# A change to a kernel

A Trainium2 kernel in raw Bass. Each change is traced through the code before it is run; then its result is given, and at the end why.

## The inputs

From the reference program:

~~~python
D_MODEL = 1024
BATCH = 1
SEQ = 1024
DEPTH = 1
DEC_BATCH = 8
DEC_SEQ = 4
PAST_LEN = 1024
PAGE_SIZE = 128
NSA_HEADS = 8
NSA_GROUPS = 2
NSA_HPG = NSA_HEADS // NSA_GROUPS
HEAD_DIM = 64
CMP_STRIDE = 16
CMP_LEN = 2 * CMP_STRIDE
CMP_HID = HEAD_DIM
SLC_BLOCK = 64
N_SEL = 16
WINDOW = 512
Q_BLOCK = 128
GLA_HEADS = 4
GLA_DK = 64
GLA_DV = 128
GLA_GATE_RANK = 16
GLA_TAU = 16.0
GLA_CHUNK = 64
D_FF = -(-8 * D_MODEL // (3 * 256)) * 256
EPS = 1e-6
NSA_Q = NSA_HEADS * HEAD_DIM
NSA_KV = 2 * NSA_GROUPS * HEAD_DIM
NSA_GATE = 3 * NSA_HEADS
GLA_QK = GLA_HEADS * GLA_DK
GLA_V = GLA_HEADS * GLA_DV
SPLIT_SIZES = (NSA_Q, NSA_KV, NSA_KV, NSA_KV, NSA_GATE, GLA_QK, GLA_QK, GLA_V, GLA_GATE_RANK, GLA_V, 2 * D_MODEL)
SPLIT_POINTS = tuple(int(s) for s in np.cumsum(SPLIT_SIZES)[:-1])
D_IN = sum(SPLIT_SIZES)
kernel_name = 'hybrid_nsa_gla_adaln_decoder_step'
~~~

The reference program's inputs, by name, type and shape:

~~~text
x_prompt: float32 [1, 1024, 1024]
x_sample: float32 [8, 4, 1024]
cache_cmp_kv: float32 [1, 80, 128, 2, 2, 64]
cache_slc_kv: float32 [1, 80, 128, 2, 2, 64]
state_win_kv: float32 [1, 8, 512, 2, 2, 64]
state_gla: float32 [1, 8, 4, 64, 128]
page_table: int32 [8, 8]
c_prompt: float32 [1, 1024]
c_sample: float32 [8, 1024]
w_ada: float32 [1, 1024, 6144]
b_ada: float32 [1, 6144]
g_pre_mix: float32 [1, 1024]
g_post_mix: float32 [1, 1024]
w_in: float32 [1, 1024, 4904]
cmp_w1_k: float32 [1, 2048, 64]
cmp_b1_k: float32 [1, 64]
cmp_w2_k: float32 [1, 64, 64]
cmp_pe_k: float32 [1, 32, 64]
cmp_w1_v: float32 [1, 2048, 64]
cmp_b1_v: float32 [1, 64]
cmp_w2_v: float32 [1, 64, 64]
cmp_pe_v: float32 [1, 32, 64]
w_gla_a2: float32 [1, 16, 256]
b_gla_a: float32 [1, 256]
gla_norm_g: float32 [1, 128]
w_nsa_o: float32 [1, 512, 1024]
w_gla_o: float32 [1, 512, 1024]
w_out: float32 [1, 1024, 1024]
g_pre_ffn: float32 [1, 1024]
g_post_ffn: float32 [1, 1024]
w_ff_gate: float32 [1, 1024, 2816]
w_ff_up: float32 [1, 1024, 2816]
w_ff_down: float32 [1, 2816, 1024]
~~~

## The kernel

This version passes the check below. Parts that the changes do not touch are left out, as marked.

~~~python
from contextlib import ExitStack
import numpy as np
import concourse.bacc as bacc
import concourse.bass as bass
from concourse import mybir
from concourse.bass_utils import run_bass_kernel_spmd
F32 = mybir.dt.float32
I32 = mybir.dt.int32
ALU = mybir.AluOpType
ACT = mybir.ActivationFunctionType
X = mybir.AxisListType.X
P = 128
D = 1024
KD = D // P
SEQ = 1024
QT = SEQ // P
NB = 8
DS = 4
ST = NB * DS
T = SEQ + ST
TT = QT + 1
# ... lines 22 to 26 left out
WIN = 512
# ... lines 28 to 32 left out
GH = 4
# ... lines 34 to 40 left out
CL = 32
# ... lines 42 to 60 left out
V_BADA, V_GPRE, V_GPOST, V_GPRE2, V_GPOST2, V_GNORM, V_B1K, V_B1V, V_N = 0, 48, 56, 64, 72, 80, 81, 82, 83
# ... lines 62 to 66 left out
def allocate(nc, ctx):
# ... lines 68 to 71 left out
    def sem(name):
        return nc.alloc_semaphore(name)
    m.sb, m.sem = sb, sem
    m.ps = ctx.enter_context(nc.psum_tensor("ps", [P, 8, 512], F32))
    m.ring = sb("ring", [P, SLOTS, KD, P])
    m.hT = sb("hT", [P, KD, T])
# ... lines 78 to 85 left out
    m.work = m.big[:, at[4]:at[5]]
# ... lines 87 to 91 left out
    m.vecT = sb("vecT", [P, V_N])
    m.peT = sb("peT", [P, 64])
# ... lines 94 to 101 left out
    m.cbias = sb("compress_bias", [P, 2])
# ... lines 103 to 110 left out
    m.w_in = [sem(f"weights_in_slot{i}") for i in range(SLOTS)]
    m.w_used = sem("weight_units_used")
    m.loads = [0] * SLOTS
    m.used = 0
    return m
def w_block(w, col, rows=D, n=P):
    return w.rearrange("(k p) n -> p k n", p=P)[:, :rows // P, col:col + n]
def dyn_block(w, unit):
    return w.rearrange("(k p) n -> p k n", p=P)[:, :, bass.ds(unit * P, P)]
def product(pe, out, w, rhs, first=True, last=True):
    nk = w.shape[1]
    for k in range(nk):
        ins = pe.matmul(out, w[:, k, :], rhs(k), start=first and k == 0, stop=last and k == nk - 1)
    return ins
def load_page(sp, m, I, cache, batch, j, out, done):
    page = sp.value_load(m.pt[0:1, bass.ds(batch * NPAGE + j, 1)], min_val=0, max_val=m.n_pool - 1)
    src = I[cache][0].rearrange("n t a g d -> n t (a g d)")[bass.ds(page, 1)]
    sp.dma_start(out, src.rearrange("o t c -> t (o c)")).then_inc(done, 16)
EARLY = 16
LATER = 48 - EARLY
def load_ada_unit(e, m, I, unit, slot, done):
    e.dma_start(m.ring[:, slot], dyn_block(I["w_ada"][0], unit)).then_inc(done, 16)
def modulation(m, dve, sums, a, b, step):
    def col(v, n=8):
        return m.vecT[:, v:v + n].unsqueeze(2).to_broadcast([P, n, NCOND])
    dve.tensor_tensor(m.modT[:, a:b, :], sums.rearrange("p (u c) -> p u c", c=NCOND),
                      col(V_BADA + a, b - a), ALU.add).then_inc(step, 1)
    dve.wait_ge(step, 1)
    n = 1
    for sec, g, plus in ((SC1, V_GPRE, 1.0), (GA1, V_GPOST, 0.0), (SC2, V_GPRE2, 1.0), (GA2, V_GPOST2, 0.0)):
        if a <= sec < b:
            v = m.modT[:, sec:sec + 8, :]
            dve.scalar_tensor_tensor(out=v, in0=v, scalar=plus, in1=col(g), op0=ALU.add, op1=ALU.mult).then_inc(step, 1)
            n += 1
    dve.wait_ge(step, n)
def first_layer_in_ring(m):
    return m.ring[:, 0:4].rearrange("p s k n -> p (s k n)").rearrange("p (t h) -> p t h", h=P)
def load_first_layer(sp, w, to, g, done):
    r = slice(64 * g, 64 * g + 64)
    sp.dma_start(to[r, :, r], w[0].rearrange("(t d) h -> d t h", d=HD)).then_inc(done, 16)
def gelu_act(act, sums, x, u, bias, r, cmp_mm, g_act, g_dve):
    act.wait_ge(cmp_mm, r + 1)
    act.activation(x, sums, ACT.Identity, bias=bias).then_inc(g_act, 1)
    act.wait_ge(g_dve, 4 * r + 3 if isinstance(r, int) else r * 4 + 3)
    act.activation(u, u, ACT.Tanh, scale=0.7978845608028654).then_inc(g_act, 1)
def gelu_dve(dve, x, u, h, r, g_act, g_dve):
    dve.wait_ge(g_act, r * 2 + 1)
    dve.tensor_tensor(u, x, x, ALU.mult).then_inc(g_dve, 1)
    dve.wait_ge(g_dve, r * 4 + 1)
    dve.tensor_scalar(u, u, 0.044715, 1.0, ALU.mult, ALU.add).then_inc(g_dve, 1)
    dve.wait_ge(g_dve, r * 4 + 2)
    dve.tensor_tensor(u, u, x, ALU.mult).then_inc(g_dve, 1)
    dve.wait_ge(g_act, r * 2 + 2)
    dve.scalar_tensor_tensor(out=h, in0=u, scalar=1.0, in1=x, op0=ALU.add, op1=ALU.mult).then_inc(g_dve, 1)
def stage_prepare(m, I, O):
    nc, ps = m.nc, m.ps
    xs = m.zT[:, 0:9, 0:D]
    rows = m.work[:, 0:P]
    pes = m.work[0:64, P:2 * P]
    cr = m.work[0:NCOND, 1024:2048]
    junk = m.work[:, 2400:2400 + D]
    ss, ms, rec, rstd = (m.work[:, 3432 + 16 * i:3432 + 16 * i + TT] for i in range(4))
    og = m.oglaT[:, :, :].rearrange("p a b -> p (a b)")
    w1 = [a[:, 0:4096].rearrange("p (t h) -> p t h", h=P) for a in (m.vgf, m.tail)]
    pages = [a.rearrange("p (j c) -> p j c", c=2 * GD) for a in
             (m.tail[:, 4096:6144], m.midw[:, 9 * T - Z_QG * T:9 * T - Z_QG * T + 2048])]
    kt = og[:, 0:2048].rearrange("p (t b n) -> p t b n", t=CS, b=2)
    x, u, h = (og[:, 2048 + P * i:2048 + P * i + 2 * 63].rearrange("p (b n) -> p b n", b=2) for i in range(3))
    vec_in, c_in, x_in = m.sem("vectors_in"), m.sem("conditions_in"), m.sem("x_in")
    id0, rows_T, rows_out = m.sem("ident_ready"), m.sem("rows_transposed"), m.sem("row_columns_ready")
    mod_step = m.sem("modulation_steps")
    sq_done, ms_done, sqrt_done, xn_done = (m.sem("squares_done"), m.sem("mean_square_steps"), m.sem("rstd_ready"),
                                            [m.sem("even_x_scaled"), m.sem("odd_x_scaled")])
    xT_done, ev_act, ev_dve = m.sem("x_tiles_transposed"), m.sem("h_written_by_act"), m.sem("h_written_by_dve")
    w_set = [m.sem("key_diagonals_zeroed"), m.sem("value_diagonals_zeroed")]
    w_ok = m.sem("compress_weights_in")
    pt_in, pages_in = m.sem("page_table_in"), [m.sem(f"past_pages_in{b}") for b in range(2)]
    turned = [m.sem(f"pages_turned{b}") for b in range(2)]
    kt_done, cmp_mm, bias_mm, bias_done = (m.sem("tokens_laid_out"), m.sem("compress_sums"), m.sem("bias_sums"),
                                           m.sem("bias_ready"))
# ... lines 191 to 196 stand in the diff
        def _(sp):
            sp.dma_start(m.pt[:, :], I["page_table"].rearrange("b j -> (b j)").unsqueeze(0)).then_inc(pt_in, 16)
            for r0, a, n in ((V_BADA, I["b_ada"], 48), (V_GPRE, I["g_pre_mix"], 8), (V_GPOST, I["g_post_mix"], 8),
                             (V_GPRE2, I["g_pre_ffn"], 8), (V_GPOST2, I["g_post_ffn"], 8)):
                sp.dma_start(rows[r0:r0 + n, :], a.rearrange("o (a b) -> (o a) b", b=P)).then_inc(vec_in, 16)
            sp.dma_start(rows[V_GNORM:V_GNORM + 1, :], I["gla_norm_g"]).then_inc(vec_in, 16)
            for half in range(2):
                c = slice(half * HD, (half + 1) * HD)
                sp.dma_start(rows[V_B1K:V_B1K + 1, c], I["cmp_b1_k"]).then_inc(vec_in, 16)
                sp.dma_start(rows[V_B1V:V_B1V + 1, c], I["cmp_b1_v"]).then_inc(vec_in, 16)
                sp.dma_start(pes[0:32, c], I["cmp_pe_k"][0]).then_inc(vec_in, 16)
                sp.dma_start(pes[32:64, c], I["cmp_pe_v"][0]).then_inc(vec_in, 16)
            sp.dma_start(cr[0:1, :], I["c_prompt"]).then_inc(c_in, 16)
            sp.dma_start(cr[1:NCOND, :], I["c_sample"]).then_inc(c_in, 16)
            sp.wait_ge(pt_in, 16)
            def pair(it, first):
                for b in range(2):
                    if not first:
                        sp.wait_ge(turned[b], it * 2)
                    for j in range(NPAGE):
                        load_page(sp, m, I, "cache_cmp_kv", it * 2 + b, j, pages[b][:, j, :], pages_in[b])
                for s in range(4):
                    if not first:
                        sp.wait_ge(m.w_used, it * 4 + (s - 3))
                    load_ada_unit(sp, m, I, it * 4 + s, s, m.w_in[s])
            pair(0, True)
            with sp.Fori(1, NP) as it:
                pair(it, False)
            for s in range(2):
                sp.wait_ge(m.w_used, EARLY - 4 + s + 1)
                load_query_unit(sp, m, I, s, s)
        @block.gpsimd
        def _(pool):
            pool.memset(m.ident[:, :], 0.0).then_inc(id0, 1)
            pool.wait_ge(id0, 1)
            pool.affine_select(out=m.ident[:, :], in_=m.ident[:, :], compare_op=ALU.not_equal, fill=1.0, base=0,
                               pattern=[[-1, P]], channel_multiplier=1).then_inc(id0, 1)
            pool.wait_ge(id0, 2)
            for i, w in enumerate((w1[0], m.w2[:, 0:1, :])):
                if i:
# ... lines 237 to 244 stand in the diff
            pe.wait_ge(vec_in, 16 * 14)
            pe.transpose(ps[:, 6, 0:V_N], rows[0:V_N, :], m.ident[0:V_N, 0:V_N])
            pe.transpose(ps[:, 6, 128:192], pes, m.ident[0:64, 0:64])
            pe.wait_ge(c_in, 32)
            for k in range(KD):
                ins = pe.transpose(ps[:, 6, 256 + 16 * k:256 + 16 * k + NCOND], cr[:, k * P:(k + 1) * P],
                                   m.ident[0:NCOND, 0:NCOND])
            ins.then_inc(rows_T, 1)
            pe.wait_ge(rows_out, 3)
            def turn(kv, it):
                for b in range(2):
                    if kv == 0:
                        pe.wait_ge(pages_in[b], it * 128 + 128)
                    for j in range(NPAGE):
                        ins = pe.transpose(ps[:, 2 * b + j // 4, (j % 4) * P:(j % 4 + 1) * P],
                                           pages[b][:, j, kv * GD:(kv + 1) * GD], m.ident[:, :])
                    ins.then_inc(turned[b], 1)
                for s in range(2 * kv, 2 * kv + 2):
                    pe.wait_ge(m.w_in[s], it * 16 + 16)
                    product(pe, ps[:, 7, bass.ds((it * 4 + s) * NCOND, NCOND)], m.ring[:, s],
                            lambda k: m.cT[:, k, :]).then_inc(m.w_used, 1)
            def sums(kv, it):
                pe.wait_ge(kt_done, it * 8 + 4 * (kv + 1))
                for t in range(CL):
                    ins = pe.matmul(ps[:, 4, 0:2 * 63], w1[kv][:, t, :], kt[:, t % CS, :, t // CS:t // CS + 63],
                                    start=t == 0, stop=t == CL - 1)
                ins.then_inc(cmp_mm, 1)
            def outs(kv, it):
                pe.wait_ge(g_dve, it * 8 + 4 * (kv + 1))
                if kv == 0:
                    ins = pe.matmul(ps[:, 5, 0:2 * 63], m.w2[:, 0, :], h, start=True, stop=True)
                else:
# ... lines 277 to 290 stand in the diff
            with pe.Fori(1, NP) as it:
                turn(0, it)
                outs(1, it - 1)
                sums(0, it)
                turn(1, it)
                outs(0, it)
                sums(1, it)
            outs(1, NP - 1)
            for g, (j, half) in enumerate(groups):
                if g >= 4:
                    pe.wait_ge(ev_act if g % 2 == 0 else ev_dve, (g - 4) // 2 + 1)
                for e in range(2):
                    pe.wait_ge(xn_done[e], 2 * half + 2)
                for i in range(4):
                    ins = pe.transpose(ps[:, g % 4, i * P:(i + 1) * P], xs[:, 4 * half + i, j * P:(j + 1) * P],
                                       m.ident[:, :])
                ins.then_inc(xT_done, 1)
            pe.wait_ge(xn_done[0], 5)
            for j in range(KD):
                ins = pe.transpose(ps[:, 4, j * ST:(j + 1) * ST], xs[0:ST, QT, j * P:(j + 1) * P],
                                   m.ident[0:ST, 0:ST])
            ins.then_inc(xT_done, 1)
        @block.scalar
        def _(act):
            for kv, (wa, wb) in enumerate((("cmp_w1_k", "cmp_w2_k"), ("cmp_w1_v", "cmp_w2_v"))):
                act.wait_ge(w_set[kv], 4)
                for g in range(2):
                    load_first_layer(act, I[wa], w1[kv], g, w_ok)
                    act.dma_start(m.w2[64 * g:64 * g + 64, kv, 64 * g:64 * g + 64], I[wb][0]).then_inc(w_ok, 16)
            def square(i, n):
                act.wait_ge(sq_done, i)
                act.activation(junk[0:n, :].unsqueeze(1), xs[0:n, bass.ds(i, 1), :], ACT.Square,
                               accum_out=ss[0:n, bass.ds(i, 1)]).then_inc(sq_done, 1)
            def round_(kv, it):
                for b in range(2):
                    act.wait_ge(turned[b], it * 2 + (kv + 1))
                    act.activation(kt[:, :, b, 0:32].rearrange("p t n -> p n t"),
                                   ps[:, 2 * b, :].rearrange("p (n t) -> p n t", t=CS), ACT.Copy).then_inc(kt_done, 1)
                square(it * 2 + (kv + 1), ST if isinstance(it, int) and 2 * it + kv + 1 == QT else P)
                gelu_act(act, ps[:, 4, 0:2 * 63].rearrange("p (b n) -> p b n", b=2), x, u, m.cbias[:, kv:kv + 1],
                         it * 2 + kv, cmp_mm, g_act, g_dve)
            act.wait_ge(x_in, 32)
            act.wait_ge(ms_done, 1)
            act.activation(junk, xs[:, 0, :], ACT.Square, accum_out=ss[:, 0:1]).then_inc(sq_done, 1)
            act.wait_ge(bias_done, 2)
            with act.Fori(0, NP - 1) as it:
                round_(0, it)
                round_(1, it)
            for kv in range(2):
                round_(kv, NP - 1)
            act.wait_ge(ms_done, 3)
            act.activation(rstd, rec, ACT.Sqrt).then_inc(sqrt_done, 1)
            act.wait_ge(sqrt_done, 1)
            for i in range(0, TT, 2):
                n = P if i < QT else ST
                act.activation(xs[0:n, i, :], xs[0:n, i, :], ACT.Copy, scale=rstd[0:n, i:i + 1]).then_inc(xn_done[0], 1)
            act.wait_ge(mod_step, 2)
            for g, (j, half) in enumerate(groups):
                if g % 2 == 0:
                    act.wait_ge(xT_done, g + 1)
                    act.activation(m.hT[:, j, half * 512:(half + 1) * 512], ps[:, g % 4, :], ACT.Identity,
                                   bias=m.modT[:, SH1 + j, 0:1], scale=m.modT[:, SC1 + j, 0:1]).then_inc(ev_act, 1)
# ... lines 353 to 358 stand in the diff
            dve.wait_ge(rows_T, 1)
            dve.tensor_copy(m.vecT[:, :], ps[:, 6, 0:V_N]).then_inc(rows_out, 1)
            dve.tensor_copy(m.peT[:, :], ps[:, 6, 128:192]).then_inc(rows_out, 1)
# ... lines 362 to 369 stand in the diff
                    dve.tensor_copy(kt[:, :, b, 32:64].rearrange("p t n -> p n t"),
                                    ps[:, 2 * b + 1, :].rearrange("p (n t) -> p n t", t=CS)).then_inc(kt_done, 1)
            def write(kv, it):
                dve.wait_ge(out_mm, it * 2 + (kv + 1))
                if kv == 0:
                    dve.tensor_scalar(m.ckT[:, bass.ds(it * 2 + 1, 2), 0:63],
                                      ps[:, 5, 0:2 * 63].rearrange("p (b n) -> p b n", b=2), 0.5, None, ALU.mult)
# ... lines 377 to 385 stand in the diff
                write(0, it)
                gelu_dve(dve, x, u, h, it * 2 + 1, g_act, g_dve)
            pair(0, True)
            with dve.Fori(1, NP) as it:
                pair(it, False)
            dve.wait_ge(sq_done, TT)
            dve.tensor_scalar(ms, ss, 1.0 / D, EPS, ALU.mult, ALU.add).then_inc(ms_done, 1)
            dve.wait_ge(ms_done, 2)
            dve.reciprocal(rec, ms).then_inc(ms_done, 1)
            write(1, NP - 1)
            dve.wait_ge(sqrt_done, 1)
            for i in range(1, TT, 2):
                dve.tensor_scalar(xs[:, i, :], xs[:, i, :], rstd[:, i:i + 1], None, ALU.mult).then_inc(xn_done[1], 1)
            dve.wait_ge(m.w_used, EARLY)
            modulation(m, dve, ps[:, 7, 0:EARLY * NCOND], 0, EARLY, mod_step)
            for g, (j, half) in enumerate(groups):
                if g % 2 == 1:
                    dve.wait_ge(xT_done, g + 1)
                    dve.tensor_scalar(m.hT[:, j, half * 512:(half + 1) * 512], ps[:, g % 4, :],
                                      m.modT[:, SC1 + j, 0:1], m.modT[:, SH1 + j, 0:1], ALU.mult, ALU.add).then_inc(
                                          ev_dve, 1)
            dve.wait_ge(xT_done, 17)
            hs = m.hT[:, :, SEQ:T].rearrange("p j (b s) -> p j b s", s=DS)
            pss = ps[:, 4, 0:KD * ST].rearrange("p (j b s) -> p j b s", b=NB, s=DS)
            dve.tensor_tensor(hs, pss, per_batch(m, SC1), ALU.mult).then_inc(mod_step, 1)
            dve.wait_ge(mod_step, 3)
            dve.tensor_tensor(hs, hs, per_batch(m, SH1), ALU.add)
    m.used += EARLY
    m.loads = [EARLY // 4] * 4 + [0] * 2
def per_batch(m, sec):
    return m.modT[:, sec:sec + 8, 1:NCOND].unsqueeze(3).to_broadcast([P, 8, NB, DS])
def load_query_unit(sp, m, I, u, slot):
    for g in range(2):
        sp.dma_start(m.ring[:, slot, :, g * HD:(g + 1) * HD],
                     w_block(I["w_in"][0], C_Q + (4 * g + u) * HD, n=HD)).then_inc(m.w_in[slot], 16)
def stage_project(m, I, O):
    nc, ps = m.nc, m.ps
    sgT = m.work[0:24, 0:T]
    kst = m.work[:, 1088:1088 + 2 * 512].rearrange("p (b c n) -> p b c n", b=2, c=4)
    summed = m.sem("z_tile_summed")
    bank_free = [m.sem(f"z_bank_free{b}") for b in range(6)]
    narrow_pad, narrow_in, narrow_out = m.sem("narrow_columns_padded"), m.sem("narrow_in"), m.sem("narrow_written")
    ones_set = m.sem("gate_ones_set")
    tposed, rows_act, rows_dve = m.sem("z_tiles_transposed"), m.sem("rows_by_act"), m.sem("rows_by_dve")
    rows_out = [m.sem("even_rows_stored"), m.sem("odd_rows_stored")]
    win_copied = m.sem("window_rows_copied")
    w_in = I["w_in"][0]
    narrow = m.work[:, 2400:2400 + KD * 56].rearrange("p (k n) -> p k n", n=56)
    u0, l0 = m.used, m.loads
    QU, ZO = 4, ZU - 4
    cols = z_columns()
    def stores(i):
        n = P if i < QT else ST
        def rows(name, half):
            if i < QT:
                a = O[name + "_p"][0, 0].rearrange("t a g d -> t (a g d)")
                first = i * P if name != "win" else i * P - (SEQ - WIN)
                return a[first:first + P, half * GD:(half + 1) * GD]
            a = O[name + "_s"][0].rearrange("b t a g d -> b t (a g d)")
            return a[:, WIN - DS:WIN, half * GD:(half + 1) * GD] if name == "win" else a[:, :, half * GD:(half + 1) * GD]
        out = [(rows("cmp", 0), kst[0:n, i % 2, 0]), (rows("cmp", 1), kst[0:n, i % 2, 3]),
               (rows("slc", 0), kst[0:n, i % 2, 1]), (rows("slc", 1), m.vtm[0:n, i, 0, :])]
        if i >= QT - WIN // P:
            out += [(rows("win", 0), kst[0:n, i % 2, 2]), (rows("win", 1), m.vtm[0:n, i, 1, :])]
        return out
    stored = [16 * sum(len(stores(j)) for j in range(i % 2, i + 1, 2)) for i in range(TT)]
    with nc.Block() as block:
        @block.sync
        def _(sp):
            sp.wait_ge(narrow_pad, 1)
            sp.dma_start(narrow[:, :, 0:RANK], w_block(w_in, C_AG, n=RANK)).then_inc(narrow_in, 16)
            sp.dma_start(narrow[:, :, 32:56], w_block(w_in, C_GN, n=24)).then_inc(narrow_in, 16)
            for u in range(2, ZU):
                sp.wait_ge(m.w_used, u0 + u - 1)
                if u < QU:
                    load_query_unit(sp, m, I, u, u % 2)
                else:
                    sp.dma_start(m.ring[:, u % 2], w_block(w_in, cols[u - QU])).then_inc(m.w_in[u % 2], 16)
            for i in range(TT):
                sp.wait_ge(rows_act, i + 1)
                sp.wait_ge(rows_dve, 2 * i + 2)
                for to, src in stores(i):
                    sp.dma_start(to, src).then_inc(rows_out[i % 2], 16)
            for i in (TT - 2, TT - 1):
                sp.wait_ge(rows_out[i % 2], stored[i])
# ... lines 471 to 479 left out
        def _(pe):
            def unit(it, s):
                for n in range(NN):
                    pe.wait_ge(bank_free[3 * s + n], it + 1)
                    ins = product(pe, ps[:, 3 * s + n, 0:NW], m.ring[:, s],
                                  lambda k: m.hT[:, k, n * NW:(n + 1) * NW])
# ... lines 486 to 488 left out
            with pe.Fori(0, QU // 2) as it:
# ... lines 490 to 492 left out
            with pe.Fori(0, ZO // 2) as it:
# ... lines 494 to 497 left out
            for n in range(NN):
                pe.wait_ge(bank_free[n], ZU // 2 + 1)
                ins = product(pe, ps[0:56, n, 0:NW], narrow, lambda k: m.hT[:, k, n * NW:(n + 1) * NW])
# ... lines 501 to 528 left out
        def _(act):
            for b in (0, 2, 4):
                act.sem_inc(bank_free[b], 1)
            with act.Fori(0, ZU // 2) as it:
# ... lines 533 to 539 left out
            for i in range(TT):
                n = P if i < QT else ST
                act.wait_ge(tposed, 3 * i + 1)
                if i >= 2:
                    act.wait_ge(rows_out[i % 2], stored[i - 2])
# ... lines 545 to 547 left out
        def _(dve):
            for b in (1, 3, 5):
                dve.sem_inc(bank_free[b], 1)
            with dve.Fori(0, ZU // 2) as it:
# ... lines 552 to 575 left out
    ins = pool.affine_select(out=ap, in_=ap, compare_op=ALU.is_ge, fill=0.0, base=base, pattern=pattern,
                             channel_multiplier=mult)
    return ins
def stage_gla(m, I, O):
    nc, ps = m.nc, m.ps
    tail = m.zT[:, Z_TAIL:ZU, :].rearrange("p a b -> p (a b)")
    ogf = m.oglaT[:, :, :].rearrange("p a b -> p (a b)")
    W = m.work
# ... lines 584 to 602 left out
    ss, ms, rec, rstd = (W[:, 64 * i:64 * i + TT * GH] for i in range(4))
# ... lines 604 to 621 left out
    with nc.Block() as block:
# ... lines 623 to 640 left out
        def _(pool):
# ... lines 642 to 656 left out
            first = [(tri.rearrange("p (c t) -> p c t", c=2), [[64, 2], [1, 64]], 0, -1),
# ... lines 658 to 668 left out
            for group in (first, second):
# ... lines 670 to 684 left out
        def _(pe):
# ... lines 686 to 700 left out
            for p in range(2):
# ... lines 702 to 722 left out
                def sums(i):
                    for hh in range(2):
                        r = slice(64 * hh, 64 * hh + 64)
                        bank = 4 + 2 * (i % 2) + hh
                        v = m.vg[:, i, 2 * p + hh, :]
                        for a in range(2):
                            pe.matmul(ps[:, bank, 0:P], am[:, i % 2, (2 * hh + a) * P:(2 * hh + a + 1) * P], v, start=a == 0, stop=False)
                        for c in range(2):
                            ins = pe.matmul(ps[64 * c:64 * c + 64, bank, 0:P],
                                            q[r, i * P + 64 * c:i * P + 64 * c + 64], S[r, 2 * i + c, :], start=False, stop=True)
                    ins.then_inc(o_mm, 1)
                scores(0)
                for i in range(QT):
# ... lines 736 to 742 left out
                    sums(i)
# ... lines 744 to 778 left out
        def _(act):
# ... lines 780 to 788 left out
            act.activation(sb_, sb_, ACT.Ln, bias=1.0).then_inc(soft_step, 1)
            act.activation(ss_, ss_, ACT.Ln, bias=1.0).then_inc(soft_step, 1)
# ... lines 791 to 814 left out
            for i in range(TT):
# ... lines 816 to 819 left out
                act.activation(sqb[i % 2][0:n], m.vg[0:n, i].rearrange("p h v -> p (h v)"), ACT.Square).then_inc(sq, 1)
# ... lines 821 to 823 left out
            for i in range(TT):
                n = P if i < QT else ST
                act.wait_ge(oT, i + 1)
                act.activation(m.oglaT[:, :, i * P:i * P + n], ps[:, i % 4, :].rearrange("p (h t) -> p h t", h=GH)[:, :, 0:n],
                               ACT.Copy, scale=m.vecT[:, V_GNORM:V_GNORM + 1]).then_inc(ow, 1)
        @block.vector
        def _(dve):
# ... lines 831 to 847 left out
            def at(a, n, t, lo=0, hi=SEQ):
                v = blocks(a, n, lo, hi)
                return v[:, :, t:t + 1].to_broadcast([P, v.shape[1], n])
            for p in range(2):
# ... lines 852 to 894 left out
                def mask(i):
# ... lines 896 to 898 left out
                    dve.scalar_tensor_tensor(out=am[:, i % 2].rearrange("p (h x) -> p h x", h=2),
                                             in0=ps[:, 2 * (i % 2):2 * (i % 2) + 2, 0:2 * P], scalar=3e38,
                                             in1=M12.rearrange("p k t -> p (k t)").unsqueeze(1).to_broadcast([P, 2, 2 * P]),
# ... lines 902 to 912 left out
                dve.tensor_tensor(amS.rearrange("p (h t) -> p h t", h=2),
                                  ps[0:ST, 1:3, 0:ST],
                                  mS.unsqueeze(1).to_broadcast([ST, 2, ST]), ALU.mult).then_inc(smp, 1)
# ... lines 916 to 919 left out
                dve.tensor_tensor(klB, klS.unsqueeze(1).to_broadcast([ST, NB, P]), bm.unsqueeze(2).to_broadcast([ST, NB, P]),
# ... lines 921 to 924 left out
                dve.tensor_tensor(S0, S0, decay[:, 16:24].unsqueeze(2).to_broadcast([P, NB, GDV]), ALU.mult).then_inc(smp, 1)
# ... lines 926 to 929 left out
            chain(dve.memset(ss, 1.0))
            for i in range(TT):
                n = P if i < QT else ST
                dve.wait_ge(sq, i + 1)
                dve.tensor_reduce(ss[0:n, i * GH:(i + 1) * GH], sqb[i % 2][0:n].rearrange("p (h v) -> p h v", h=GH),
                                  X, ALU.add).then_inc(nrm, 1)
            dve.wait_ge(nrm, TT)
            dve.tensor_scalar(ms, ss, 1.0 / GDV, EPS, ALU.mult, ALU.add).then_inc(nrm, 1)
# ... lines 938 to 940 left out
            for i in range(TT):
                n = P if i < QT else ST
                dve.tensor_tensor(m.vg[0:n, i], m.vg[0:n, i],
                                  rstd[0:n, i * GH:(i + 1) * GH].unsqueeze(2).to_broadcast([n, GH, GDV]),
                                  ALU.mult).then_inc(scaled, 1)
def stage_compress(m, I, O):
    nc, ps = m.nc, m.ps
    w1 = [first_layer_in_ring(m), m.tail[:, 0:4096].rearrange("p (t h) -> p t h", h=P)]
    kt = [m.work[:, 1024 * i:1024 * (i + 1)].rearrange("p (t n) -> p t n", t=CS) for i in range(2)]
    x, u, h = ([m.midw[:, 128 * i + 64 * kv:128 * i + 64 * kv + 63] for kv in range(2)] for i in range(3))
    w_set, w_ok = m.sem("prompt_block_diagonal_zeroed"), m.sem("prompt_value_weights_in")
    kt_done, cmp_mm = m.sem("prompt_tokens_laid_out"), m.sem("prompt_compress_sums")
    g_act, g_dve, out_mm = m.sem("prompt_gelu_by_act"), m.sem("prompt_gelu_by_dve"), m.sem("prompt_compressed_products")
    with nc.Block() as block:
        @block.sync
        def _(sp):
            sp.wait_ge(w_set, 2)
            for g in range(2):
                load_first_layer(sp, I["cmp_w1_v"], w1[1], g, w_ok)
        @block.gpsimd
        def _(pool):
            for g in range(2):
                pool.memset(w1[1][64 * g:64 * g + 64, :, 64 - 64 * g:128 - 64 * g], 0.0).then_inc(w_set, 1)
        @block.tensor
        def _(pe):
            for kv in range(2):
                if kv:
                    pe.wait_ge(w_ok, 32)
                pe.wait_ge(kt_done, 2)
                for t in range(CL):
                    ins = pe.matmul(ps[:, kv, 0:63], w1[kv][:, t, :], kt[kv][:, t % CS, t // CS:t // CS + 63],
                                    start=t == 0, stop=t == CL - 1)
# ... lines 973 to 981 left out
        def _(act):
            act.activation(kt[1].rearrange("p t n -> p n t"),
                           m.zT[:, Z_VC, 0:SEQ].rearrange("p (n t) -> p n t", t=CS), ACT.Copy).then_inc(kt_done, 1)
            for kv in range(2):
                gelu_act(act, ps[:, kv, 0:63], x[kv], u[kv], m.cbias[:, kv:kv + 1], kv, cmp_mm, g_act, g_dve)
# ... lines 987 to 998 left out
def stage_samples(m, I, O):
    nc, ps = m.nc, m.ps
    W, tail = m.work, m.tail
# ... lines 1002 to 1004 left out
    kv = [a.rearrange("p (j c) -> p j c", c=2 * GD) for a in (m.vgf[:, 0:2048], m.vgf[:, 2048:4096],
                                                             m.midw[:, 0:2048], m.midw[:, 2048:4096])]
# ... lines 1007 to 1050 left out
    with nc.Block() as block:
# ... lines 1052 to 1068 left out
        def _(pool):
# ... lines 1070 to 1086 left out
            with pool.Fori(1, LATER // 4) as it:
# ... lines 1088 to 1173 left out
        def _(act):
            for r, (q, br) in enumerate(seq):
# ... lines 1176 to 1184 left out
                act.activation(S[:, 0:L], ps[:, 0, 0:63] if br == 0 else S[:, 0:L], ACT.Exp, bias=nmx,
                               accum_out=den).then_inc(ex, 1)
# ... lines 1187 to 1192 left out
        def _(dve):
# ... lines 1194 to 1221 left out
            for r, (q, br) in enumerate(seq):
# ... lines 1223 to 1231 left out
                if br == 0:
                    dve.tensor_reduce(nmx, ps[:, 0, 0:63], X, ALU.max, negate=True).then_inc(s_ok, 1)
                else:
                    nk = KJ[br] * P
                    if br == 1:
                        dve.tensor_tensor(S[:, 0:nk].rearrange("p (j t) -> p j t", t=SLC),
                                          ps[:, 0:2, :].rearrange("p a b -> p (a b)").rearrange("p (j t) -> p j t", t=SLC),
                                          drop.unsqueeze(2).to_broadcast([P, NSLC, SLC]), ALU.add)
# ... lines 1240 to 1243 left out
                    dve.tensor_reduce(nmx, S[:, 0:L], X, ALU.max, negate=True).then_inc(s_ok, 1)
                dve.wait_ge(ex, r + 1)
                chain(dve.reciprocal(rden, den))
                if br == 0:
# ... lines 1248 to 1250 left out
                    chain(dve.tensor_reduce(imp, hp[:, 4:4 + 4 * NJ].rearrange("p (j n) -> p j n", n=4), X, ALU.add))
                    chain(dve.tensor_tensor(imp, imp, hp[:, 8:8 + 4 * NJ].rearrange("p (j n) -> p j n", n=4)[:, :, 0], ALU.add))
                    chain(dve.tensor_reduce(mn, imp, X, ALU.min))
                    chain(dve.scalar_tensor_tensor(out=t14, in0=imp, scalar=mn, in1=iota[:, 1:1 + NJ], op0=ALU.is_le,
                                                   op1=ALU.mult))
                    chain(dve.tensor_reduce(jd, t14, X, ALU.max))
# ... lines 1257 to 1283 left out
def stage_attention(m, I, O):
    nc, ps = m.nc, m.ps
    W, tail, vgf = m.work, m.tail, m.vgf
# ... lines 1287 to 1314 left out
    before = lambda w: w - 2 if w >= 2 else -1
    with nc.Block() as block:
# ... lines 1317 to 1320 left out
        def _(pool):
# ... lines 1322 to 1329 left out
            for ap, pattern, base, mult in ((wc[:, 0, :], [[1, P]], -1, -1), (wc[:, 1, :], [[-1, P]], 0, 1),
                                            (cm, [[P, QT], [-CS, 64]], 1 - CL, 1)):
# ... lines 1332 to 1334 left out
        def _(pe):
# ... lines 1336 to 1357 left out
            def turn(it, w, a):
                p = p0[w] + a
                piece(pe, pt, it, before(p))
                if a == 0:
                    item(pe, ex, it, w)
                if w == 0:
                    for j in range(4):
                        ins = pe.transpose(ps[:, 4 + p % 2, j * P:(j + 1) * P], Pb[0][:, (4 * a + j) * P:(4 * a + j + 1) * P],
                                           m.ident[:, :])
                else:
                    for j in range(min(4, len(keys[w]) - 4 * a)):
                        ins = pe.transpose(ps[:, 4 + p % 2, j * P:(j + 1) * P],
                                           Pb[w % 2][:, (4 * a + j) * P:(4 * a + j + 1) * P], m.ident[:, :])
                ins.then_inc(pT, 1)
# ... lines 1372 to 1387 left out
            with pe.Fori(0, HP) as it:
                score(it, 0)
                last = None
                for w in range(N):
                    if w + 1 < N:
                        score(it, w + 1)
                    for a in range(npc[w]):
                        turn(it, w, a)
# ... lines 1396 to 1409 left out
        def _(act):
# ... lines 1411 to 1416 left out
            def exps(it, w):
# ... lines 1418 to 1427 left out
                else:
                    n = len(keys[w]) * P
                    act.activation(Pb[w % 2][:, 0:n],
                                   ps[:, 2 * (w % 2):2 * (w % 2) + 2, :].rearrange("p a b -> p (a b)")[:, 0:n], ACT.Exp,
                                   bias=nmx[w % 2], accum_out=den[w % 4]).then_inc(ex, 1)
# ... lines 1433 to 1440 left out
            with act.Fori(0, HP) as it:
# ... lines 1442 to 1455 left out
        def _(dve):
# ... lines 1457 to 1465 left out
            def maxima(it, w):
                br, qt, g = items[w]
                item(dve, qk, it, w)
                if w == 0:
                    v = Pb[0].rearrange("p (c n) -> p c n", n=64)
                    piece(dve, pT, it, -1)
                    chain(it, dve.tensor_tensor(v.rearrange("p (i g) n -> p i g n", g=2),
                                                ps[:, 0:2, :].rearrange("p a (i g n) -> p (a i) g n", g=2, n=64),
                                                cm.unsqueeze(2).to_broadcast([P, QT, 2, 64]), ALU.add))
                    chain(it, dve.tensor_reduce(mx, v, X, ALU.max))
                    chain(it, dve.scalar_tensor_tensor(out=mx, in0=mx, scalar=NEG / 10, in1=mx, op0=ALU.is_gt, op1=ALU.mult))
                    dve.tensor_tensor(v, v, mx.unsqueeze(2).to_broadcast([P, 16, 64]), ALU.subtract).then_inc(s_ok, 1)
                else:
# ... lines 1479 to 1486 left out
                    dve.tensor_reduce(nmx[w % 2], row[:, 0:n * P], X, ALU.max, negate=True).then_inc(s_ok, 1)
            def output(it, w):
                br, qt, g = items[w]
                if w == 0:
                    item(dve, ex, it, 0)
                    v = Pb[0].rearrange("p (c n) -> p c n", n=64)
                    chain(it, dve.tensor_reduce(den16, v, X, ALU.add))
# ... lines 1494 to 1499 left out
                    dve.tensor_tensor(oa[:, bass.ds(it, 1)].rearrange("p o i g d -> p (o i g) d"),
                                      ps[:, 6:8, :].rearrange("p a (c d) -> p (a c) d", d=HD),
                                      fac16.unsqueeze(2).to_broadcast([P, 16, HD]), ALU.mult).then_inc(o_ok, 1)
# ... lines 1503 to 1510 left out
            with dve.Fori(0, HP) as it:
# ... lines 1512 to 1527 left out
def stage_merge(m, I, O):
    nc, ps = m.nc, m.ps
    W = m.work
# ... lines 1531 to 1535 left out
    step_mm, sig, mul, bank, add = (m.sem("merge_step_summed"), m.sem("merge_sigmoids"), m.sem("merge_products"),
                                    m.sem("merge_banks_free"), m.sem("merged_written"))
# ... lines 1538 to 1549 left out
    with nc.Block() as block:
        @block.sync
        def _(sp):
# ... lines 1553 to 1558 left out
            with sp.Fori(1, KD // 2) as it:
# ... lines 1560 to 1567 left out
        def _(pe):
            for u in range(GH):
                pe.wait_ge(m.w_in[u], 16 * (l0[u] + 1))
                for n in range(NN):
# ... lines 1572 to 1574 left out
                    ins = product(pe, ps[:, b, 0:NW], m.ring[:, u], lambda k: m.hT[:, k, n * NW:(n + 1) * NW])
# ... lines 1576 to 1582 left out
            with pe.Fori(0, KD // 2) as it:
                for jj in range(2):
# ... lines 1585 to 1587 left out
                    for n in range(NN):
# ... lines 1589 to 1592 left out
                        last = [product(pe, ps[:, b + c, 0:NW], m.ring[:, 3 * jj + c], lambda k: m.hT[:, k, tok])
# ... lines 1594 to 1613 left out
        def _(act):
# ... lines 1615 to 1621 left out
            with act.Fori(0, KD // 2) as it:
# ... lines 1623 to 1630 left out
        def _(dve):
# ... lines 1632 to 1637 left out
            with dve.Fori(0, KD // 2) as it:
# ... lines 1639 to 1646 left out
        def _(pool):
# ... lines 1648 to 1654 left out
            with pool.Fori(0, KD // 2) as it:
# ... lines 1656 to 1664 left out
def stage_mix(m, I, O):
    nc, ps = m.nc, m.ps
# ... lines 1667 to 1673 left out
    xr = m.hT[:, :, :].rearrange("p k t -> p (k t)")[:, 0:QT * D].rearrange("p (i d) -> p i d", d=D)
    xs = m.vg[0:ST].rearrange("p i h v -> p (i h v)")[:, 0:D]
    x_in, summed, bank = m.sem("x_rows_in"), m.sem("mix_tile_summed"), [m.sem(f"mix_bank_free{b}") for b in range(6)]
# ... lines 1677 to 1681 left out
    with nc.Block() as block:
        @block.sync
        def _(sp):
            sp.dma_start(xr, I["x_prompt"][0].rearrange("(i p) d -> p i d", p=P)).then_inc(x_in, 16)
            sp.dma_start(xs, I["x_sample"].rearrange("b s d -> (b s) d")).then_inc(x_in, 16)
            with sp.Fori(1, KD // 2) as it:
# ... lines 1688 to 1694 left out
        def _(pool):
# ... lines 1696 to 1699 left out
            with pool.Fori(0, KD // 2) as it:
# ... lines 1701 to 1714 left out
        def _(pe):
            with pe.Fori(0, KD // 2) as it:
# ... lines 1717 to 1730 left out
            pe.wait_ge(x_in, 32)
# ... lines 1732 to 1739 left out
            for k in range(KD):
                ins = pe.transpose(ps[:, 3, k * ST:(k + 1) * ST], xs[:, k * P:(k + 1) * P], m.ident[0:ST, 0:ST])
# ... lines 1742 to 1749 left out
        def _(act):
            with act.Fori(0, KD // 2) as it:
                for t in range(6):
# ... lines 1753 to 1758 left out
                    act.activation(sq[t % 4], ps[:, t, 0:NW], ACT.Square).then_inc(sq_ok, 1)
            act.wait_ge(r_ok, 2)
            act.activation(rst, rst, ACT.Sqrt).then_inc(r_ok, 1)
            for g, (h, k) in enumerate(groups):
# ... lines 1763 to 1765 left out
                act.activation(sq2[g % 4], m.x2T[:, k, 512 * h:512 * (h + 1)], ACT.Square).then_inc(sq2_ok, 1)
            act.wait_ge(x2_ok, G + 1)
            act.activation(sqs, m.x2T[:, :, SEQ:T], ACT.Square).then_inc(sq2_ok, 1)
            act.wait_ge(r_ok, 5)
            act.activation(rst, rst, ACT.Sqrt).then_inc(r_ok, 1)
            for g, (h, k) in enumerate(groups):
                v = m.hT[:, k, 512 * h:512 * (h + 1)]
                act.wait_ge(n_ok, g + 1)
                act.activation(v, v, ACT.Identity, scale=m.modT[:, SC2 + k, 0:1], bias=m.modT[:, SH2 + k, 0:1]).then_inc(
                    h_ok, 1)
        @block.vector
        def _(dve):
# ... lines 1778 to 1791 left out
            with dve.Fori(0, KD // 2) as it:
# ... lines 1793 to 1811 left out
            chain(dve.tensor_tensor(v, v, rst[:, SEQ:T].unsqueeze(1).to_broadcast([P, KD, ST]), ALU.mult))
# ... lines 1813 to 1816 left out
            dve.tensor_reduce(m.acc[:, SEQ:T], sqs.rearrange("p k t -> p t k"), X, ALU.add).then_inc(x2_ok, 1)
# ... lines 1818 to 1823 left out
            for g, (h, k) in enumerate(groups):
                dve.tensor_tensor(m.hT[:, k, 512 * h:512 * (h + 1)], m.x2T[:, k, 512 * h:512 * (h + 1)],
                                  rst[:, 512 * h:512 * (h + 1)], ALU.mult).then_inc(n_ok, 1)
            hs = m.hT[:, :, SEQ:T]
            hb = hs.rearrange("p k (b s) -> p k b s", s=DS)
            chain(dve.tensor_tensor(hs, v, rst[:, SEQ:T].unsqueeze(1).to_broadcast([P, KD, ST]), ALU.mult))
# ... lines 1830 to 1833 left out
def stage_ffn_up(m, I, O):
    nc, ps = m.nc, m.ps
# ... lines 1836 to 1841 left out
    with nc.Block() as block:
        @block.sync
        def _(sp):
            with sp.Fori(1, IT) as it:
# ... lines 1846 to 1857 left out
        def _(pe):
            with pe.Fori(0, IT) as it:
                for hh in range(2):
                    for c in range(2):
                        pe.wait_ge(m.w_in[2 + 2 * hh + c], it * 16 + 16 * (l0[2 + 2 * hh + c] + 1))
                    for n in range(NN):
                        t = 3 * hh + n
                        pe.wait_ge(bank, it * 6 + (t + 1))
                        last = [product(pe, ps[:, 2 * n + c, 0:NW], m.ring[:, 2 + 2 * hh + c],
                                        lambda k: m.hT[:, k, n * NW:(n + 1) * NW]) for c in range(2)]
# ... lines 1868 to 1873 left out
        def _(act):
            with act.Fori(0, IT) as it:
# ... lines 1876 to 1883 left out
        def _(dve):
            dve.sem_inc(bank, 3)
            with dve.Fori(0, IT) as it:
                for hh in range(2):
                    for n in range(NN):
# ... lines 1889 to 1892 left out
                        dve.tensor_tensor(m.guT[:, bass.ds(it * 2 + hh, 1), n * NW:(n + 1) * NW],
                                          sg[t].unsqueeze(1), ps[:, 2 * n + 1:2 * n + 2, 0:NW], ALU.mult).then_inc(bank, 1)
# ... lines 1895 to 1901 left out
def stage_ffn_down(m, I, O):
    nc, ps = m.nc, m.ps
# ... lines 1904 to 1915 left out
    with nc.Block() as block:
        @block.sync
        def _(sp):
            with sp.Fori(1, KD // 2) as it:
# ... lines 1920 to 1932 left out
        def _(pool):
# ... lines 1934 to 1937 left out
            with pool.Fori(0, KD // 2) as it:
# ... lines 1939 to 1945 left out
        def _(pe):
            with pe.Fori(0, KD // 2) as it:
                for s in range(2):
                    for c, (a, b) in enumerate(DOWN):
                        pe.wait_ge(m.w_in[3 * s + c], it * 16 + 16 * (l0[3 * s + c] + 1))
                        for n in range(NN):
                            if c == 0:
                                pe.wait_ge(bank[3 * s + n], it + 1)
                            ins = product(pe, ps[:, 3 * s + n, 0:NW], m.ring[:, 3 * s + c, 0:b - a],
                                          lambda k: m.guT[:, a + k, n * NW:(n + 1) * NW], first=c == 0, last=c == 2)
# ... lines 1956 to 1977 left out
        def _(act):
            with act.Fori(0, KD // 2) as it:
                for t in range(6):
# ... lines 1981 to 1986 left out
                    act.activation(sq[t % 4], ps[:, t, 0:NW], ACT.Square).then_inc(sq_ok, 1)
# ... lines 1988 to 1998 left out
        def _(dve):
# ... lines 2000 to 2006 left out
            with dve.Fori(0, KD // 2) as it:
                for t in range(6):
                    s, n = t // 3, t % 3
                    dve.wait_ge(sq_ok, it * 6 + (t + 1))
                    dve.tensor_copy(m.hT[:, bass.ds(it * 2 + s, 1), n * NW:(n + 1) * NW], ps[:, t:t + 1, 0:NW]).then_inc(
# ... lines 2012 to 2023 left out
            for g, (h, k) in enumerate(groups):
                f, v = m.hT[:, k, 512 * h:512 * (h + 1)], m.x2T[:, k, 512 * h:512 * (h + 1)]
# ... lines 2026 to 2028 left out
            f, v = m.hT[:, :, SEQ:T], m.x2T[:, :, SEQ:T]
            fb = f.rearrange("p k (b s) -> p k b s", s=DS)
            chain(dve.tensor_tensor(f, f, rst[:, SEQ:T].unsqueeze(1).to_broadcast([P, KD, ST]), ALU.mult))
# ... lines 2032 to 2061 left out
~~~

## The check

Each version is built for the chip and then run in the instruction-level simulator with its race detector on. The run must end, and the outputs must be finite and agree with the reference within bounds. A version can fail by a data race, a semaphore race, a deadlock, NaN or inf, wrong values, a read of memory that it has not written, or a refusal by the build. The simulator fills memory that was never written with NaN and refuses most reads of bytes that still belong to an earlier tile.

## Change 1, to the kernel above

~~~diff
--- before.py
+++ after.py
@@ -191,6 +191,11 @@
     g_act, g_dve, out_mm = m.sem("gelu_by_act"), m.sem("gelu_by_dve"), m.sem("compressed_products")
     groups = [(j, h) for h in range(2) for j in range(KD)]
     NP = NB // 2
+    hf = m.hT[:, :, :].rearrange("p a b -> p (a b)")
+    wp = [hf[:, 4096 * kv:4096 * (kv + 1)].rearrange("p (t h) -> p t h", h=P) for kv in range(2)]
+    pos = [m.work[:, 640 + P * kv:640 + P * (kv + 1)] for kv in range(2)]
+    one = m.work[:, 900:901]
+    pos_mul, pos_sum = m.sem("position_products"), m.sem("position_sums")
     assert 2 * 2 * NP == EARLY
     with nc.Block() as block:
         @block.sync
@@ -237,8 +242,15 @@
                     pool.wait_ge(w_set[0], 2)
                 for g in range(2):
                     pool.memset(w[64 * g:64 * g + 64, :, 64 - 64 * g:128 - 64 * g], 0.0).then_inc(w_set[0], 1)
+            pool.wait_ge(w_ok, 128)
+            pool.wait_ge(rows_out, 3)
             pool.dma_start(xs[:, 0:QT, :], I["x_prompt"][0].rearrange("(i p) d -> p i d", p=P)).then_inc(x_in, 16)
             pool.dma_start(xs[0:ST, QT, :], I["x_sample"].rearrange("b s d -> (b s) d")).then_inc(x_in, 16)
+            for kv in range(2):
+                if kv:
+                    pool.wait_ge(pos_mul, 1)
+                pool.tensor_tensor(wp[kv], w1[kv], m.peT[:, 32 * kv:32 * kv + 32].unsqueeze(2).to_broadcast([P, CL, P]),
+                                   ALU.mult).then_inc(pos_mul, 1)
         @block.tensor
         def _(pe):
             pe.wait_ge(id0, 2)
@@ -277,14 +289,13 @@
                     for b in range(2):
                         ins = pe.matmul(ps[0:63, 5, b * P:(b + 1) * P], h[:, b, :], m.w2[:, 1, :], start=True, stop=True)
                 ins.then_inc(out_mm, 1)
+            turn(0, 0)
             pe.wait_ge(w_ok, 128)
+            sums(0, 0)
+            pe.wait_ge(pos_sum, 3)
             for kv in range(2):
-                for t in range(CL):
-                    ins = pe.matmul(ps[:, 6, 400 + kv:401 + kv], w1[kv][:, t, :], m.peT[:, 32 * kv + t:32 * kv + t + 1],
-                                    start=t == 0, stop=t == CL - 1)
+                ins = pe.matmul(ps[:, 6, 400 + kv:401 + kv], pos[kv], one, start=True, stop=True)
             ins.then_inc(bias_mm, 1)
-            turn(0, 0)
-            sums(0, 0)
             turn(1, 0)
             outs(0, 0)
             sums(1, 0)
@@ -353,6 +364,7 @@
         @block.vector
         def _(dve):
             dve.memset(ss, 1.0).then_inc(ms_done, 1)
+            dve.memset(one, 1.0).then_inc(pos_sum, 1)
             for w in (w1[1], m.w2[:, 1:2, :]):
                 for g in range(2):
                     dve.memset(w[64 * g:64 * g + 64, :, 64 - 64 * g:128 - 64 * g], 0.0).then_inc(w_set[1], 1)
@@ -362,8 +374,6 @@
             dve.tensor_copy(m.cT[:, :, :],
                             ps[:, 6, 256:384].rearrange("p (k c) -> p k c", c=16)[:, :, 0:NCOND]).then_inc(rows_out, 1)
             dve.wait_ge(rows_out, 3)
-            dve.wait_ge(bias_mm, 1)
-            dve.tensor_tensor(m.cbias[:, :], ps[:, 6, 400:402], m.vecT[:, V_B1K:V_B1K + 2], ALU.add).then_inc(bias_done, 2)
             def lay_out(kv, it):
                 for b in range(2):
                     dve.wait_ge(turned[b], it * 2 + (kv + 1))
@@ -377,9 +387,18 @@
                 else:
                     dve.tensor_scalar(m.cvt[0:63, bass.ds(it * 2 + 1, 2), :],
                                       ps[0:63, 5, 0:2 * P].rearrange("p (b n) -> p b n", b=2), 0.5, None, ALU.mult)
+            def bias():
+                for kv in range(2):
+                    dve.wait_ge(pos_mul, kv + 1)
+                    dve.tensor_reduce(pos[kv], wp[kv].rearrange("p t h -> p h t"), X, ALU.add).then_inc(pos_sum, 1)
+                dve.wait_ge(bias_mm, 1)
+                dve.tensor_tensor(m.cbias[:, :], ps[:, 6, 400:402], m.vecT[:, V_B1K:V_B1K + 2], ALU.add).then_inc(
+                    bias_done, 2)
             def pair(it, first):
                 lay_out(0, it)
-                if not first:
+                if first:
+                    bias()
+                else:
                     write(1, it - 1)
                 gelu_dve(dve, x, u, h, it * 2, g_act, g_dve)
                 lay_out(1, it)
~~~

### Trace

1. Diff, in order.
 - Hunk 1 adds `wp` (two 4096-element slices of `m.hT`), `pos` (`m.work` columns 640..767 and 768..895), `one` (column 900), and semaphores `pos_mul` and `pos_sum`.
 - Hunk 2 makes the gpsimd queue wait `w_ok` 128 and `rows_out` 3, then issue the two x DMAs, then two `tensor_tensor` products into `wp`.
 - Hunk 3 alters the tensor queue. The 64 small bias matmuls become two matmuls into bank 6, columns 400 and 401, and `turn(0, 0)` and `sums(0, 0)` move in front of them.
 - Hunk 4 adds a vector memset of `one`, incrementing `pos_sum`.
 - Hunk 5 removes the early `bias_mm` wait and the `cbias` add.
 - Hunk 6 adds `bias()`, called in `pair(0, True)` between `lay_out(0, 0)` and `gelu_dve`.
 - The scalar queue is not touched.

2. New buffers: do they fit and are they free? `hT` holds 8 * T = 8 * 1056 = 8448 elements per partition, and `wp` ends at 8192. In `m.work`, `rows` and `pes` end at 256, `cr` starts at 1024, and `junk` starts at 2400. The range 640..900 meets none of those. The first printed writers of `hT` in this stage are the `ev_act` and `ev_dve` evictions near its end, after `act.wait_ge(mod_step, 2)` and vector program order past `bias()`. The spaces close. The definition of `m.big` is left out, so aliases behind it cannot be checked.

3. gpsimd queue: are the waits reachable, and are the operands written? `w_ok` gets 2 kv * 2 g * 2 DMAs * 16 = 128 from the scalar queue. That queue waits `w_set[0]` 4 (four gpsimd memsets, all issued before the new wait) and `w_set[1]` 4 (four vector memsets). Both lie before any dependence on x, so 128 is reached.
 `rows_out` 3 comes from the three vector copies after `rows_T`, which needs `vec_in` 16*14, `c_in` 32 and the identity. The `vec_in` count is 5 + 1 + 8 = 14 DMAs, which agrees.
 The products read `w1[kv]`, complete at `w_ok` 128 (the zeroed parts are ordered through `w_set` and the scalar queue), and `m.peT`, complete at `rows_out` 3. All operands are fp32 in SBUF, and GpSimd touches no PSUM. The shapes are [128, 32, 128] with `peT` [128, 32, 1] broadcast. `pos_mul` reaches 1 and then 2. This queue finishes.

4. x arrival: `x_in` reaches 32 some time after step 3's waits. The scalar queue's `act.wait_ge(x_in, 32)` then passes, as does `ms_done` 1 from the `ss` memset. The first Square runs and increments `sq_done` to 1. The next scalar line is `act.wait_ge(bias_done, 2)`. This line stays in front of the Fori that holds every `round_`.

5. Who raises `bias_done`? Only the `cbias` add in `bias()` on the vector queue, by 2, after `dve.wait_ge(bias_mm, 1)`. Who raises `bias_mm`? Only `ins.then_inc(bias_mm, 1)` on the tensor queue, now placed after `turn(0, 0)`, the `w_ok` wait, `sums(0, 0)` and the `pos_sum` wait. The question is whether `sums(0, 0)` can finish before `bias_done`.

6. Tensor queue, trip 0. `turn(0, 0)` waits `pages_in[b]` 128, which is 8 page loads of 16 if `NPAGE` is 8 (PAST_LEN 1024 / PAGE_SIZE 128). The transposes go to banks 0..3, and each `turned[b]` becomes 1. Two modulation units wait `m.w_in[0]` and `m.w_in[1]` at 16, which the sync queue's `pair(0, True)` supplies without waiting on other engines. Then `sums(0, 0)` runs `pe.wait_ge(kt_done, it * 8 + 4 * (kv + 1))`, which is `kt_done` at least 4.

7. Sources of `kt_done`. The vector queue's `lay_out(0, 0)` does one `tensor_copy(kt[:, :, b, 32:64] ...)` per b, each incrementing by 1, for 2 in all. The scalar queue's `round_(0, 0)` does one activation into `kt[:, :, b, 0:32]` per b, for the other 2. No other increment is printed for this stage, and every queue's lines around trip 0 are visible.
 - The vector queue cannot supply the missing 2. After `lay_out(0, 0)` it enters `bias()`, where `pos_mul` 1 and 2 pass and two reductions bring `pos_sum` to 1 + 2 = 3. It then stops at `bias_mm` 1. Its next `kt_done` increments are in `lay_out(1, 0)`, later in program order.
 - The scalar queue cannot supply them either, since `round_(0, 0)` stands behind `bias_done` 2.

 The values freeze at `kt_done` = 2, `bias_mm` = 0 and `bias_done` = 0. Tensor waits for scalar (`kt_done` 4), scalar waits for vector (`bias_done` 2), and vector waits for tensor (`bias_mm` 1). This is a closed cycle of three in-order queues, and no schedule avoids it. In the version before, the bias matmuls preceded `turn(0, 0)` and the vector add preceded `lay_out`, so the scalar wait was met first. The move left that wait in its old place.

8. Could the scalar engine run the `kt` activation ahead of its wait? The Trainium skill states that the ScalarE queue is strict FIFO, and the wait is an earlier instruction on that queue, so it could not. `Fori(0, NP - 1)` also begins only after it.

9. Could another fault be met before the stall?
 - The `pos` reductions read `wp` after the matching `pos_mul` count, and one engine raises that semaphore in order.
 - `one` is written by the vector memset that gives `pos_sum` its first count. The tensor wait for 3 needs all three vector increments, so no different increments can meet it.
 - The reduce takes `p h t` of shape [128, 128, 32] over the last axis into [128, 128], fp32 in SBUF, which is legal.
 - The bias matmuls would be [128, 128] by [128, 1] into bank 6, whose earlier vector readers are ordered by `rows_out` 3. They are never reached.
 - In banks 0..3, `lay_out` reads bank 2b+1 only after `turned[b]` 1, and the tensor queue writes other banks meanwhile. Nothing collides.
 - `x_in` moving later only delays the scalar queue.

 None of these comes first.

10. Weighing. The certain fault is the cycle `kt_done` → `bias_done` → `bias_mm` in the first trip, independent of timing. The arithmetic of the rewritten bias looks consistent (a sum over t of w1 times position, then a sum over partitions by the column of ones), but it never completes. No race or illegal operand appears ahead of it in the printed lines. The forecast is a run that stops with the tensor, scalar and vector queues waiting on each other.

Verdict before the run: it deadlocks (chance of passing: 3 in 100).

### Result

The version deadlocked.

~~~text
DeadlockException: Deadlock detected!
simulate(): machine quiescent with 40 timeline(s) still parked — deadlock:
  Core 0: PE waits for ACT, ACT waits for DVE, DVE waits for PE.
  The program has branches, so an instruction said to be still to come may never run.
  Core 0: PE is stuck at I-749 (Matmult, kernel.py:281): tokens_laid_out (Sem130) is 2 and must be >= 4. ACT I-1207 (Activation
~~~

## Trying a fix

Step 7 found this cycle. PE's `tokens_laid_out` at 2, needing 4, is `kt_done` in `sums(0, 0)`. ACT's missing two copies stand behind `act.wait_ge(bias_done, 2)`. That wait belongs before `gelu_act`, the first reader of `m.cbias`. The message is cut inside its ACT entry.

~~~diff
--- before.py
+++ after.py
@@ -339,4 +339,5 @@
                                    ps[:, 2 * b, :].rearrange("p (n t) -> p n t", t=CS), ACT.Copy).then_inc(kt_done, 1)
                 square(it * 2 + (kv + 1), ST if isinstance(it, int) and 2 * it + kv + 1 == QT else P)
+                act.wait_ge(bias_done, 2)
                 gelu_act(act, ps[:, 4, 0:2 * 63].rearrange("p (b n) -> p b n", b=2), x, u, m.cbias[:, kv:kv + 1],
                          it * 2 + kv, cmp_mm, g_act, g_dve)
@@ -344,5 +345,4 @@
             act.wait_ge(ms_done, 1)
             act.activation(junk, xs[:, 0, :], ACT.Square, accum_out=ss[:, 0:1]).then_inc(sq_done, 1)
-            act.wait_ge(bias_done, 2)
             with act.Fori(0, NP - 1) as it:
                 round_(0, it)
~~~

ACT now makes its two copies first, so `kt_done` reaches 4, PE runs `sums(0, 0)` and raises `bias_mm`, and DVE raises `bias_done`. The wait repeats harmlessly each round because its count stays at 2. Every `m.cbias` read remains ordered. The remaining risk is a fault hidden by the stall, such as an alias behind left-out allocations or the products and reductions through `wp`; the printed ranges and counts look sound. Chance of passing: 88 in 100.

The patched version passed the check.

The pass confirms that the three queues no longer block one another and that the rewritten bias gives values within bounds; the patched version was not run on a chip. The patch cures the fault and keeps the whole change. `act.wait_ge(x_in, 32)` still stands ahead of the scalar copies, so `sums(0, 0)` still waits for the x load.

## Why change 1 failed

The deciding rule comes from the code: queues that run in order close a cycle when each one's wait stands ahead of the increment that the next queue needs. A chip would hang as well (not run): the Trainium skill makes ScalarE's queue strict FIFO and names unsatisfiable semaphore waits as a cause of hangs.

The trace in hindsight. The forecast was right. Step 7 decided it, with steps 5 and 6 setting out the chain, and step 8 closes the way out by ScalarE's FIFO order. One clause is false: step 4 says that the Fori holds every `round_`, but the two calls `round_(kv, NP - 1)` stand after it. They too come behind the `bias_done` wait, so the verdict does not change. Step 2 rested partly on the left-out `m.big` layout, and step 6 on `NPAGE` being 8; the run reached the `kt_done` wait, so the page wait before it was met. The failing run left the bias arithmetic unjudged; the patched version runs it unchanged and passes, which agrees with step 10.

To carry over. When a block that signals one semaphore is moved behind a wait on another engine, follow that wait to its producer and check that the producer's queue does not wait, earlier in its order, for the moved signal or for one raised only after it, as `bias_done` is raised only after `bias_mm`.
